# A change to a kernel

A Trainium2 kernel in raw Bass. Each change is traced through the code before it is run; then its result is given, and at the end why.

## The inputs

From the reference program:

~~~python
D_MODEL = 1024
BATCH = 1
SEQ = 128
DEPTH = 4
DEC_BATCH = 1
DEC_SEQ = 256
PAST_LEN = 128
GRID_W = 64
N_MIXERS = 3
N_LAYERS_DA = (DEPTH + 2) // 3
N_LAYERS_RWKV = (DEPTH + 1) // 3
N_LAYERS_SWA = DEPTH // 3
Q_BLOCK = 128
ROPE_BASE = 10000.0
NORM_EPS = 1e-6
D_FF = 4 * D_MODEL
NEG_INF = -1e30
DA_HEAD_DIM = 64
DA_HEADS = D_MODEL // (2 * DA_HEAD_DIM)
RWKV_HEAD = 64
RWKV_HEADS = D_MODEL // RWKV_HEAD
RWKV_DECAY_LORA = 64
RWKV_ICLR_LORA = 64
RWKV_GATE_LORA = 128
RWKV_GN_EPS = 64e-5
SWA_HEAD_DIM = 64
SWA_HEADS = D_MODEL // SWA_HEAD_DIM
SWA_KV_HEADS = SWA_HEADS // 4
SWA_GROUP = SWA_HEADS // SWA_KV_HEADS
WINDOW = 128
kernel_name = 'hybrid_diffusion_prefix_trunk_step'
f32 = jnp.float32
~~~

The reference program's inputs, by name, type and shape:

~~~text
x_prompt: float32 [1, 128, 1024]
x_sample: float32 [1, 256, 1024]
cache_da_k: float32 [1, 2, 128, 8, 128]
cache_da_v: float32 [1, 2, 128, 8, 128]
state_rwkv: float32 [1, 1, 2, 16, 64, 64]
cache_swa_k: float32 [1, 1, 128, 4, 64]
cache_swa_v: float32 [1, 1, 128, 4, 64]
c: float32 [1, 1024]
c_ctx: float32 [1024]
ada_w: float32 [4, 1024, 6144]
ada_b: float32 [4, 6144]
mlp_w1: float32 [4, 1024, 4096]
mlp_w2: float32 [4, 4096, 1024]
da_wqkv: float32 [2, 1024, 3072]
da_q_norm: float32 [2, 64]
da_k_norm: float32 [2, 64]
da_lambda: float32 [2, 4, 64]
da_subln: float32 [2, 128]
da_wo: float32 [2, 1024, 1024]
rwkv_mu: float32 [1, 6, 1024]
rwkv_wrkv: float32 [1, 3, 1024, 1024]
rwkv_w0: float32 [1, 2, 1024]
rwkv_w1: float32 [1, 2, 1024, 64]
rwkv_w2: float32 [1, 2, 64, 1024]
rwkv_a0: float32 [1, 2, 1024]
rwkv_a1: float32 [1, 2, 1024, 64]
rwkv_a2: float32 [1, 2, 64, 1024]
rwkv_g1: float32 [1, 1024, 128]
rwkv_g2: float32 [1, 128, 1024]
rwkv_k_k: float32 [1, 1024]
rwkv_k_a: float32 [1, 1024]
rwkv_r_k: float32 [1, 16, 64]
rwkv_ln_w: float32 [1, 1024]
rwkv_ln_b: float32 [1, 1024]
rwkv_wo: float32 [1, 1024, 1024]
swa_wqkv: float32 [1, 1024, 1536]
swa_q_norm: float32 [1, 64]
swa_k_norm: float32 [1, 64]
swa_sink: float32 [1, 16]
swa_wo: float32 [1, 1024, 1024]
~~~

## The kernel

This version passes the check below. Parts that the changes do not touch are left out, as marked.

~~~python
import math
from contextlib import ExitStack
import numpy as np
import concourse.bass as bass
from concourse import mybir
F32 = mybir.dt.float32
F32R = mybir.dt.float32r
ACT = mybir.ActivationFunctionType
ALU = mybir.AluOpType
AX_X = mybir.AxisListType.X
P = 128
D = 1024
KT = D // P
CTX, LAT, PAST = 128, 256, 128
TOK = CTX + LAT
# ... lines 16 to 26 left out
DECAY = math.exp(-0.5)
NEG_INF = -1e30
SCALE = HD ** -0.5
GROUPS = ((0, slice(0, CTX)), (1, slice(CTX, TOK)))
SLAB = 256
SLOTS = 4
ADA_SLOTS = 3
ADA_UNITS = 6 * D // SLAB
CONST_COLS = {}
# ... lines 36 to 89 left out
def build(nc, I, O):
    ctx = ExitStack()
    with ctx:
# ... lines 93 to 95 left out
        def sem(name):
            if name not in sems:
                sems[name] = ctx.enter_context(nc.semaphore(name))
            return sems[name]
        const = sb("const", CONST_N)
        K = {n: const[:, s] for n, s in CONST_COLS.items()}
# ... lines 102 to 108 left out
        slab = sb("slab", SLOTS, KT, SLAB)
# ... lines 110 to 119 left out
        def bank(b, *shape):
            n = int(np.prod(shape))
            v = psum[:, b, 0:n]
            return v if len(shape) == 1 else v.rearrange("p (a b) -> p a b", a=shape[0])
# ... lines 124 to 142 left out
        class Link:
# ... lines 144 to 150 left out
            def close(self):
                add(**{self.name: self.n})
# ... lines 153 to 169 left out
        def load_unit(sp, name, u):
# ... lines 171 to 174 left out
            sp.dma_start(slab[:, g % SLOTS], src(u)).then_inc(slab_ready[g % SLOTS], 16)
# ... lines 176 to 212 left out
        def ada_take(dve, layer, it):
# ... lines 214 to 216 left out
            dst = mod[:, layer, bass.ds(it * n, n), :].rearrange("p (s h) g -> p h s g", h=2)
# ... lines 218 to 227 left out
        def stat_act(act, k, squares):
            nc.scalar.activation(squares[:, k], xT[:, k], ACT.Square).then_inc(sem("sq_ready"), 1)
# ... lines 230 to 240 left out
        def norm_act(act, layer, half, out):
            norm_std(act, layer)
            act.wait_ge(sem("mod_ready"), 2 * (layer + 1))
            for k in range(KT):
                act.wait_ge(sem("xn_ready"), base("h_ready") + k + 1)
                for g, t in GROUPS:
                    ins = nc.scalar.activation(out(k, g), hT[:, k, t], ACT.Identity,
                                               scale=mod[:, layer, (3 * half + 1) * KT + k, g:g + 1],
                                               bias=mod[:, layer, 3 * half * KT + k, g:g + 1])
                ins.then_inc(sem("h_ready"), 1)
        def norm_dve(dve, link, layer=None, half=None):
# ... lines 252 to 281 left out
        def setup(following, room):
# ... lines 283 to 314 left out
            with nc.Block() as block:
# ... lines 316 to 325 left out
                def _(act):
                    for dst, s in loads:
                        act.dma_start(dst, s).then_inc(sem("rows_in"), 16)
                    for dst, s in x_loads:
                        act.dma_start(dst, s).then_inc(sem("x_in"), 16)
# ... lines 331 to 350 left out
                        nc.tensor.transpose(bank(i, n), rows[0:n, i], K["ident"][0:n, 0:n])\
# ... lines 352 to 423 left out
        def mlp(layer, following):
# ... lines 425 to 431 left out
            with nc.sbuf_tensor(f"parts{layer}", [P, 4 * KT * TOK + 6 * KT * SLAB + KT * CONDW], F32R) as parts, \
# ... lines 433 to 438 left out
                with nc.Block() as block:
                    @block.sync
                    def _(sp):
                        def quarter(i, last):
                            for r in range(UNITS):
                                if not (last and r >= SLOTS):
# ... lines 445 to 449 left out
                                    sp.dma_start(slab[:, slot], mlp_slab(layer, i + q, n)).then_inc(slab_ready[slot], 16)
# ... lines 451 to 476 left out
                                            pe.wait_ge(sem("hid_ready"), hb + k + 1 + i * KT)
# ... lines 478 to 502 left out
                    def _(act):
                        def hi(r, i):
# ... lines 505 to 507 left out
                            nc.scalar.activation(w[:, r % 2, 0], slab[:, g % SLOTS], ACT.Copy).then_inc(sem("hi_ready"), 1)
                        def hid_hi(n, i):
# ... lines 510 to 512 left out
                            nc.scalar.activation(hid[:, 0, n], hT[:, n], ACT.Square).then_inc(sem("hid_hi"), 1)
# ... lines 514 to 538 left out
                        for k in range(KT):
                            act.wait_ge(sem("h_ready"), base("h_ready") + k + 1)
                            nc.scalar.activation(h[:, 0, k], hT[:, k], ACT.Copy).then_inc(sem("h_hi"), 1)
# ... lines 542 to 555 left out
                                pool.wait_ge(sem("hid_sq"), hb + n + 1 + i * KT)
                                nc.gpsimd.tensor_tensor(hid[:, 1, n], square[:, n % 4], hid[:, 0, n].bitcast(F32), ALU.subtract)\
                                    .then_inc(sem("hid_ready"), 1)
# ... lines 559 to 569 left out
                                    dve.wait_ge(sem("hid_ready"), hb + n - 3 + i * KT)
                                nc.vector.tensor_tensor(square[:, n % 4], hT[:, n], hT[:, n], ALU.mult)\
                                    .then_inc(sem("hid_sq"), 1)
# ... lines 573 to 637 left out
        def qk_pe(pe, start, n_tiles, dst, ws):
            for n in range(n_tiles + 2):
# ... lines 640 to 656 left out
                if n >= 2:
# ... lines 658 to 660 left out
                    nc.tensor.matmul(bank(4 + m % 2, LAT), K["swap32"], dst(m)[:, CTX:TOK], start=True, stop=True)\
                        .then_inc(sem("partner"), 1)
        def qk_act(act, start, n_tiles, ws):
            runs, hb = run_after[start - 1] if start else 0, base("head_sq")
            for n in range(n_tiles + 1):
                if n < n_tiles:
                    act.wait_ge(run_done, runs + n + 1)
                    start_at(act, "head_norm", hb + n - 1)
                    nc.scalar.activation(ws["raw"][:, n % 2], bank(n % 2, TOK), ACT.Copy).then_inc(acc_taken, 1)
                    start_at(act, "head_sum", hb + n - 1)
                    act.wait_ge(acc_taken, base("acc_taken") + n + 1)
                    nc.scalar.activation(ws["sq"][:, n % 2], ws["raw"][:, n % 2], ACT.Square)\
                        .then_inc(sem("head_sq"), 1)
                if n >= 1:
# ... lines 675 to 677 left out
                    nc.scalar.activation(ws["rinv"][:, m % 2], bank(2 + m % 2, TOK), ACT.Sqrt, scale=1.0 / HD,
                                         bias=K["eps"]).then_inc(sem("head_std"), 1)
        def qk_dve(dve, link, n_tiles, dst, gain, ws):
            hb = base("head_sq")
            for n in range(n_tiles + 1):
                if n < n_tiles:
                    dve.wait_ge(sem("head_std"), hb + n + 1)
                    link(nc.vector.reciprocal(ws["rinv"][:, n % 2], ws["rinv"][:, n % 2]))
                    nc.vector.scalar_tensor_tensor(dst(n), ws["raw"][:, n % 2], gain(n), ws["rinv"][:, n % 2],
                                                   ALU.mult, ALU.mult).then_inc(sem("head_norm"), 1)
                if n >= 1:
                    m = n - 1
                    x = dst(m)[:, CTX:TOK]
                    dve.wait_ge(sem("partner"), hb + m + 1)
                    nc.vector.tensor_tensor(ws["turn"][:, m % 2], bank(4 + m % 2, LAT), K["sin"], ALU.mult)\
                        .then_inc(sem("partner_taken"), 1)
                    link(nc.vector.tensor_tensor(x, x, K["cos"], ALU.mult))
                    link(nc.vector.tensor_tensor(x, x, ws["turn"][:, m % 2], ALU.add))
        def v_pe(pe, start, units, g):
            for u in units:
                has_slab(pe, start + u)
                for t in range(TT):
                    start_at(pe, "acc_taken", base("acc_taken") + g - 1)
                    for k in range(KT):
                        mm = nc.tensor.matmul(bank(g % 2, SLAB), hT[:, k, t * P:(t + 1) * P],
                                              slab[:, (start + u) % SLOTS, k], start=k == 0, stop=k == KT - 1)
                    mm.then_inc(run_done, 1)
                    g += 1
        def v_act(act, start, units, g, v):
            runs = run_after[start - 1] if start else 0
            for i, u in enumerate(units):
                for t in range(TT):
                    act.wait_ge(run_done, runs + g + 1)
                    nc.scalar.activation(v[:, t, i * SLAB:(i + 1) * SLAB], bank(g % 2, SLAB), ACT.Copy)\
                        .then_inc(acc_taken, 1)
                    g += 1
        def turn_keys_pe(pe, kc, k, n, before):
# ... lines 715 to 717 left out
            for src, b0 in ((lambda c: kc[:, c * P:(c + 1) * P], 6), (lambda c: k[:, c, 0:CTX], 2)):
                for c in range(n):
                    mm = nc.tensor.transpose(bank(b0 + c // 4, 4, P)[:, c % 4], src(c), K["ident"])
                mm.then_inc(sem("keys_turned"), 1)
        cache_loads = [0]
        def turn_keys_act(act, k, kout, n):
            b = base("keys_turned")
            for i in range(2):
                act.wait_ge(sem("keys_turned"), b + i + 1)
                for q in range(0, n, 4):
                    m = min(4, n - q)
                    src = bank((6, 2)[i] + q // 4, m, P)
                    dst = k[:, q:q + m, TOK:TOK + PAST] if i == 0 else \
                        kout[:, q * P:(q + m) * P].rearrange("p (c t) -> p c t", c=m)
                    ins = nc.scalar.activation(dst, src, ACT.Copy)
# ... lines 733 to 737 left out
        def da(layer, following, room):
# ... lines 739 to 741 left out
            ws = {"raw": c(2, TOK), "sq": c(2, TOK), "rinv": c(2, TOK), "turn": c(2, LAT)}
# ... lines 743 to 749 left out
            def dst(n):
# ... lines 751 to 754 left out
            with nc.Block() as block:
# ... lines 756 to 763 left out
                def _(pe):
                    qk_pe(pe, start, n_tiles, dst, ws)
# ... lines 766 to 777 left out
                def _(dve):
                    link = Link(dve, "dve_step")
                    norm_dve(dve, link, layer, 0)
                    qk_dve(dve, link, n_tiles, dst, gain, ws)
                    link.close()
# ... lines 783 to 787 left out
            def keys(t):
                return (slice(0, CTX), (0,)) if t == 0 else (slice(CTX, TOK + PAST), (1, 2, 3))
            with nc.Block() as block:
                @block.tensor
                def _(pe):
                    for i in range(N + 2):
                        if i < N:
# ... lines 795 to 797 left out
                            for m in range(2):
                                r = slice(HD * m, HD * m + HD)
# ... lines 800 to 802 left out
                        if 1 <= i <= N:
# ... lines 804 to 807 left out
                            for b in range(len(vb)):
                                mm = nc.tensor.transpose(bank(4 + u % 2, TT, P)[:, b], pr[:, u % 2, b * P:(b + 1) * P],
                                                         K["ident"])
                            mm.then_inc(sem("pr_turned"), 1)
                        if i >= 2:
# ... lines 813 to 818 left out
                            for b, w in enumerate(vb):
# ... lines 820 to 824 left out
                def _(dve):
# ... lines 826 to 848 left out
                    link.close()
                @block.scalar
                def _(act):
                    for i in range(N + 2):
                        if i < N:
# ... lines 854 to 856 left out
                            for m in range(2):
                                nc.scalar.activation(probs[:, i % 2, m, 0:n], bank(2 * (i % 2) + m, n), ACT.Exp,
                                                     scale=SCALE, bias=neg[:, i % 2, 2 + m:3 + m],
                                                     accum_out=total[:, i % 2, m:m + 1]).then_inc(sem("exp_done"), 1)
                        if 1 <= i <= N:
# ... lines 862 to 865 left out
                            nc.scalar.activation(prT[:, u % 2, 0:n], bank(4 + u % 2, n), ACT.Copy)\
                                .then_inc(sem("prT_ready"), 1)
                        if i >= 2 and units[i - 2][1] == TT - 1:
                            h = units[i - 2][0]
                            act.wait_ge(sem("pv_done"), ub + i - 1)
                            nc.scalar.activation(o[:, h], bank(6 + h % 2, TOK), ACT.Copy).then_inc(sem("o_ready"), 1)
            add(unit=N, exp_done=2 * N)
            sb_ = base("o_sq")
            with nc.Block() as block:
# ... lines 875 to 878 left out
                def _(pe):
                    for h in range(KT):
                        pe.wait_ge(sem("o_sq"), sb_ + h + 1)
                        start_at(pe, "o_std", sb_ + h - 1)
                        nc.tensor.matmul(bank(2 + h % 2, TOK), K["ones"], hT[:, h], start=True, stop=True)\
# ... lines 884 to 886 left out
                def _(act):
                    for h in range(KT):
                        nc.scalar.activation(hT[:, h], o[:, h], ACT.Square).then_inc(sem("o_sq"), 1)
                    for h in range(KT):
                        act.wait_ge(sem("o_sum"), sb_ + h + 1)
                        start_at(act, "o_norm", sb_ + h - 1)
                        nc.scalar.activation(ws["rinv"][:, h % 2], bank(2 + h % 2, TOK), ACT.Sqrt, scale=1.0 / P,
                                             bias=K["eps"]).then_inc(sem("o_std"), 1)
                    wo_act(act, hT)
                @block.vector
                def _(dve):
# ... lines 898 to 903 left out
                    link.close()
# ... lines 905 to 911 left out
        def swa(layer, following, room):
# ... lines 913 to 915 left out
            ws = {"raw": c(2, TOK), "sq": c(2, TOK), "rinv": c(2, TOK), "turn": c(2, LAT)}
# ... lines 917 to 924 left out
            def dst(n):
# ... lines 926 to 929 left out
            with nc.Block() as block:
# ... lines 931 to 939 left out
                def _(pe):
                    qk_pe(pe, start, n_tiles, dst, ws)
# ... lines 942 to 945 left out
                    for i in range(2):
                        nc.tensor.matmul(bank(2 + i, TOK + PAST), K["swap64"], k[:, i], start=True, stop=True)\
                            .then_inc(sem("keys_swapped"), 1)
                @block.scalar
                def _(act):
# ... lines 951 to 958 left out
                    for i in range(2):
                        act.wait_ge(sem("keys_swapped"), i + 1)
                        nc.scalar.activation(k2[:, i], bank(2 + i, TOK + PAST), ACT.Copy)
                @block.vector
                def _(dve):
                    link = Link(dve, "dve_step")
                    norm_dve(dve, link, layer, 0)
                    qk_dve(dve, link, n_tiles, dst, gain, ws)
                    link.close()
# ... lines 968 to 974 left out
            def keys(t):
                return (slice(0, CTX), (0,)) if t == 0 else (slice(CTX, TOK + PAST), (1, 2, 3))
            with nc.Block() as block:
                @block.tensor
                def _(pe):
                    for i in range(N + 2):
                        if i < N:
# ... lines 982 to 985 left out
                            for m in range(2):
                                r = slice(HD * m, HD * m + HD)
# ... lines 988 to 991 left out
                        if 1 <= i <= N:
# ... lines 993 to 996 left out
                            for m in range(2):
                                for b in range(len(vb)):
                                    mm = nc.tensor.transpose(bank(4 + m, TT, P)[:, b],
                                                             probs[:, u % 2, m, b * P:(b + 1) * P], K["ident"])
                            mm.then_inc(sem("pr_turned"), 1)
                        if i >= 2:
# ... lines 1003 to 1009 left out
                            for m in range(2):
                                for b, w in enumerate(vb):
# ... lines 1012 to 1017 left out
                def _(dve):
# ... lines 1019 to 1049 left out
                    link.close()
                @block.scalar
                def _(act):
                    for i in range(N + 2):
                        if i < N:
# ... lines 1055 to 1058 left out
                            for m in range(2):
                                p = probs[:, i % 2, m, 0:n]
                                nc.scalar.activation(p, p, ACT.Exp, bias=x[:, 2 + m:3 + m],
                                                     accum_out=total[:, i % 2, m:m + 1]).then_inc(sem("exp_done"), 1)
                            nc.scalar.activation(total[:, i % 2, 2:4], x[:, 4:6], ACT.Exp).then_inc(sem("exp_done"), 1)
                        if 1 <= i <= N:
# ... lines 1065 to 1068 left out
                            nc.scalar.activation(prT[:, u % 2, :, 0:n], psum[:, 4:6, 0:n], ACT.Copy)\
                                .then_inc(sem("prT_ready"), 1)
                        if i >= 2 and units[i - 2][1] == TT - 1:
                            h = units[i - 2][0]
                            act.wait_ge(sem("pv_done"), ub + i - 1)
                            nc.scalar.activation(o[:, h], bank(6 + h % 2, TOK), ACT.Copy).then_inc(sem("o_ready"), 1)
# ... lines 1075 to 1091 left out
        V_MU, V_W0, V_A0, V_KK, V_KA, V_RK, V_LNW, V_LNB, V_1KA = 0, 6, 8, 10, 11, 12, 13, 14, 15
# ... lines 1093 to 1096 left out
        def step_loads(sp, j, stage_in):
# ... lines 1098 to 1100 left out
            else:
                sp.wait_ge(sem("lora"), j * 5)
            for i, w in enumerate((I["rwkv_w2"][0].rearrange("z r d -> (z r) d"),
                                   I["rwkv_a2"][0].rearrange("z r d -> (z r) d"), I["rwkv_g2"][0])):
                sp.dma_start(slab[:, 3, i, 0:P], w[:, bass.ds(j * P, P)]).then_inc(sem("l_in"), 16)
            if j:
                sp.wait_ge(sem("v_proj"), j)
            for m in (1, 0, 2):
                sp.dma_start(slab[:, m, :, 0:P],
# ... lines 1110 to 1113 left out
            for z in range(2):
                for hh in range(2):
                    r = slice(64 * hh, 64 * hh + 64)
# ... lines 1117 to 1120 left out
        def rwkv(layer, following, room):
            c = Carve(room)
            xs = c(3, KT, TOK)
            mids = c(3, TOK)
            stage_in, stage_out, S = c(2, P), c(2, P), c(2, 2, P)
# ... lines 1126 to 1129 left out
            with nc.Block() as block:
                @block.gpsimd
                def _(pool):
# ... lines 1133 to 1136 left out
                    nc.gpsimd.memset(S, 0.0)
                @block.scalar
                def _(act):
                    for i, w in enumerate((I["rwkv_w1"][0], I["rwkv_a1"][0])):
# ... lines 1141 to 1147 left out
                    for i, f in enumerate((ACT.Tanh, ACT.Copy, ACT.Sigmoid)):
                        ins = nc.scalar.activation(mids[:, i], bank(2 + i, TOK), f)
                    ins.then_inc(sem("tile_done"), 1)
                @block.vector
                def _(dve):
# ... lines 1153 to 1155 left out
                    for k in range(KT):
# ... lines 1157 to 1170 left out
                        for m in (3, 4, 5, 0, 1, 2):
                            dst = xs[:, m, k] if m < 3 else mixed[:, k % 2, m - 3]
                            for g, t in GROUPS:
                                n = t.stop - t.start
                                ins = nc.vector.scalar_tensor_tensor(
                                    dst[:, t], d[:, t], vecs[:, (V_MU + m) * KT + k:(V_MU + m) * KT + k + 1],
# ... lines 1177 to 1179 left out
                    link.close()
# ... lines 1181 to 1188 left out
                        mm.then_inc(sem("mix_used" if k < KT - 1 else "mids_done"), 1)
                @block.sync
                def _(sp):
                    step_loads(sp, 0, stage_in)
            norm_counts()
# ... lines 1194 to 1200 stand in the diff
            pp, pi = c(2, NCH, CH + 1), c(2, TOK)
            AR, bT, kTil = c(2, NCH, 2, CH), c(2, TOK), c(2, TOK)
            LB, MC = spare(2, 6, 2 * CH), spare(2, 6, 2 * CH)
            LM, T = spare(2, 6, P), c(2, 6, P)
            TTr = [slab[:, z, 0:6, P:2 * P] for z in range(2)]
            X = [slab[:, 2 + z, 0:6, P:2 * P] for z in range(2)]
# ... lines 1207 to 1221 left out
            PER = dict(raw=6, tile_done=1, lora=5, k_proj=1, r_proj=1, v_proj=1, k_in=1, rec_in=1, v_in=1, pj=1, kk_sum=1, kk_sq=1, kk_std=1, kk_max=1, v_turned=1, s0_turned=2,
# ... lines 1223 to 1225 left out
                       r_done=8, r_in=8, u_done=8, u_in=8, s_done=8, s_new=6, y_in=1, y_sum=1, mean=1, yc=1, yc_sq=1,
                       var=1, gn_std=1, bonus_in=1, bonus_sum=1, fin_turned=1, fin_ready=1, zero=1, bb=2,
                       state_in=64, state_out=64, w_in=48, l_in=48, dstep=0, pstep=0)
            class Step:
                def __init__(self, eng, j):
                    self.eng, self.j, self.made = eng, j, {}
                def wait(self, name, k, back=0):
                    v = self.j * PER[name] + (k + START.get(name, 0) - back * PER[name])
                    self.eng.wait_ge(sem(name), v)
                def inc(self, name, ins):
                    self.made[name] = self.made.get(name, 0) + 1
                    ins.then_inc(sem(name), 1)
                def link(self, name, ins):
                    self.inc(name, ins)
                    self.wait(name, self.made[name])
                def close(self):
                    for n, m in self.made.items():
                        assert m == PER[n], (n, m, PER[n])
            START = {"tile_done": 1}
            PER["dstep"], PER["pstep"] = DSTEPS, PSTEPS
# ... lines 1246 to 1248 left out
            def half(z, s):
                cp = s % 2 if z == 0 else 1 - s % 2
                return slice(CH * cp, CH * cp + CH)
            idx = [(hh, tt) for hh in range(2) for tt in range(TT)]
            with nc.Block() as block:
# ... lines 1254 to 1260 left out
                def _(pe):
                    def projections(j):
                        pe.wait_ge(sem("w_in"), 48 * (j + 1))
                        for name, m, b in (("k_proj", 1, 1), ("r_proj", 0, 5)):
                            for k in range(KT):
                                mm = nc.tensor.matmul(bank(b, TOK), slab[:, m, k, 0:P], xs[:, m, k],
# ... lines 1267 to 1271 left out
                        for t in range(TT):
                            for k in range(KT):
                                mm = nc.tensor.matmul(bank(1, TT, P)[:, t], xs[:, 2, k, t * P:(t + 1) * P],
                                                      slab[:, 2, k, 0:P], start=k == 0, stop=k == KT - 1)
                                if t == TT - 1 and k == KT - 1:
# ... lines 1277 to 1298 stand in the diff
                            st.inc("s0_turned", nc.tensor.transpose(bank((2, 6)[z], P), stage_in[:, z], K["ident"]))
                        st.wait("kk_sq", 1)
                        st.wait("v_in", 1)
                        st.inc("kk_sum", nc.tensor.matmul(bank(1, TOK), K["blocks"], sq, start=True, stop=True))
                        for t in range(TT):
                            mm = nc.tensor.transpose(bank(0, TT, P)[:, t], vtok[:, t], K["ident"])
                        st.inc("v_turned", mm)
                        for z in range(2):
                            st.wait("raw", 6)
# ... lines 1308 to 1313 left out
                            for half_, (name, src, b) in enumerate((("prod1", bT, 0), ("prod2", kTil, 2))):
                                if half_:
                                    st.wait("kt_ready", z + 1)
                                for hh in range(2):
                                    r = slice(64 * hh, 64 * hh + 64)
                                    for ch in range(NCH):
                                        q = slice(CH * (ch % 2), CH * (ch % 2) + CH)
# ... lines 1321 to 1326 left out
                        for z in range(2):
                            st.wait("lb_ready", z + 1)
                            for hh in range(2):
                                r = slice(64 * hh, 64 * hh + 64)
                                for ch in range(NCH):
                                    q = slice(CH * (ch % 2), CH * (ch % 2) + CH)
# ... lines 1333 to 1336 left out
                        for z in range(2):
                            st.wait("mc_ready", z + 1)
                            for i, src in enumerate((bT, kTil)):
                                for t in range(TT):
                                    mm = nc.tensor.transpose(bank(4 * z + 2 + i, TT, P)[:, t],
                                                             src[:, z, t * P:(t + 1) * P], K["ident"])
# ... lines 1343 to 1369 left out
                        for s in range(4):
                            for z in range(2):
                                q = half(z, s)
                                st.wait("x_ready", 9 + z)
                                if s:
                                    st.wait("s_new", S_NEW[(z, s - 1)])
                                    st.wait("r_in", 2 * (s - 1) + z + 1)
                                for stream, ch in chunks(z, s):
                                    at = stream * P
                                    nc.tensor.matmul(psum[q, 4 * z, at:at + P], AR[:, z, ch, 0], S[:, z, stream],
# ... lines 1380 to 1401 left out
                            for z in range(2):
                                q = half(z, s)
                                st.wait("u_in", 2 * s + z + 1)
                                for stream, ch in chunks(z, s):
                                    t, at = ch // 2, ch * CH
                                    nc.tensor.matmul(psum[:, 4 * z + 3, at:at + CH], S[:, z, stream], AR[:, z, ch, 1],
                                                     start=True, stop=False)
                                    for hh in range(2):
                                        r = slice(64 * hh, 64 * hh + 64)
# ... lines 1411 to 1417 left out
                                    if s < 3:
                                        a2 = stream * P
                                        nc.tensor.matmul(psum[:, 4 * z + 2, a2:a2 + P], tok[q, z, 0, t],
                                                         U[q, z, a2:a2 + P], start=True, stop=False)
                                        mm = nc.tensor.matmul(psum[:, 4 * z + 2, a2:a2 + P], tok[q, z, 1, t],
# ... lines 1423 to 1441 stand in the diff
                    def take(j, name, done, dst, b):
                        act.wait_ge(sem(done), j + 1)
                        nc.scalar.activation(dst, bank(b, TOK), ACT.Copy).then_inc(sem(name), 1)
                    def take_values(j):
                        take(j, "v_in", "v_proj", vtoks[:, j % 2].rearrange("p t c -> p (t c)"), 1)
# ... lines 1447 to 1465 stand in the diff
                                                                  scale=-DECAY))
                            st.inc("powers", nc.scalar.activation(pi[:, z], cum[:, z], ACT.Exp, scale=DECAY))
                        st.wait("kk_max", 1)
                        st.inc("kk_std", nc.scalar.activation(inv, inv, ACT.Sqrt))
# ... lines 1470 to 1475 stand in the diff
                            st.wait("tok_turned", z + 1)
                            st.inc("tok_ready", nc.scalar.activation(
                                tok[:, z].rearrange("p a t c -> p a (t c)"), psum[:, 4 * z + 2:4 * z + 4, 0:TOK], ACT.Copy))
                        for n in range(1, LEVELS):
                            for z in range(2):
# ... lines 1481 to 1484 left out
                                st.inc("x_ready", nc.scalar.activation(six(X[z]), banks(4 * z), ACT.Copy))
                        for s in range(4):
                            for z in range(2):
# ... lines 1488 to 1492 left out
                                st.inc("r_in", nc.scalar.activation(R[q, z, 0:n], psum[q, 4 * z, 0:n], ACT.Copy))
                            for z in range(2):
# ... lines 1495 to 1499 left out
                                st.inc("u_in", nc.scalar.activation(U[q, z, 0:n], psum[q, 4 * z, 2 * P:2 * P + n], ACT.Copy))
                            if j < KT - 1 and s == 1:
                                take(j + 1, "k_in", "k_proj", kT, 1)
                            if j < KT - 1 and s == 2:
                                st.wait("bonus_in", 1)
# ... lines 1505 to 1538 stand in the diff
                            st.wait("bb", z + 1)
                            st.inc("kd_ready", nc.gpsimd.tensor_tensor(kd[:, z], kT, kd[:, z], ALU.mult))
                        st.wait("rec_in", 1)
                        for z in range(2):
                            st.wait("powers", 2 * z + 1)
                            st.inc("r_ready", nc.gpsimd.tensor_tensor(AR[:, z, :, 1], own(rT), pp[:, z, :, 1 - z:CH + 1 - z],
# ... lines 1545 to 1548 left out
                        for z in range(2):
# ... lines 1550 to 1552 left out
                            st.inc("tt_ready", nc.gpsimd.tensor_tensor(TTr[z], TTr[z], over(K["ident"], 6), ALU.add))
# ... lines 1554 to 1556 left out
                                st.wait("x_done", 2 * (n - 2) + z + 1)
                                level(n, z)
                        st.link("pstep", nc.gpsimd.tensor_tensor(bonus, kd[:, 0], kd[:, 1], ALU.add))
                        st.link("pstep", nc.gpsimd.tensor_tensor(bonus, bonus, rT, ALU.mult))
                        st.inc("bonus_in", nc.gpsimd.tensor_scalar(bonus, bonus, par[:, V_RK:V_RK + 1], None, ALU.mult))
# ... lines 1562 to 1577 stand in the diff
                                                                 par[:, V_1KA:V_1KA + 1], ALU.mult, ALU.add))
                        st.wait("kk_sum", 1)
                        st.inc("kk_max", nc.vector.tensor_scalar(inv, bank(1, TOK), 1e-24, None, ALU.max))
                        st.wait("kk_std", 1)
                        link(nc.vector.reciprocal(inv, inv))
                        st.wait("k_in", 1)
                        link(nc.vector.scalar_tensor_tensor(kn, kT, par[:, V_KK:V_KK + 1], inv, ALU.mult, ALU.mult))
                        for z in range(2):
                            link(nc.vector.tensor_tensor(rate[:, z], rate[:, z], kn, ALU.mult))
                            st.wait("powers", 2 * z + 2)
                            st.inc("bt_ready", nc.vector.tensor_tensor(bT[:, z], rate[:, z], pi[:, z], ALU.mult))
# ... lines 1589 to 1593 left out
                        for z in range(2):
                            for name, dst, b, prod in (("lb_ready", LB, 0, "prod1"), ("mc_ready", MC, 2, "prod2")):
# ... lines 1596 to 1598 left out
                                st.inc(name, nc.vector.tensor_tensor(
                                    dst[:, z].rearrange("p (h t) c -> p h t c", h=2), src, m, ALU.mult))
                        for z in range(2):
# ... lines 1602 to 1607 left out
                            st.inc("t_ready", nc.vector.tensor_tensor(T[:, z], T[:, z], over(K["ident"], 6), ALU.add))
# ... lines 1609 to 1620 left out
                        for s in range(3):
                            for z in range(2):
# ... lines 1623 to 1625 left out
                                for stream, ch in cs:
                                    pc = pp[:, z, ch, end:end + 1]
                                    ins = nc.vector.scalar_tensor_tensor(fresh[:, z, stream], psum[:, 4 * z + 2, stream * P:(stream + 1) * P],
                                                                         pc, K["blocks"], ALU.mult, ALU.mult)
                                link(ins)
                                for stream, ch in cs:
                                    pc = pp[:, z, ch, end:end + 1]
                                    ins = nc.vector.scalar_tensor_tensor(S[:, z, stream], S[:, z, stream], pc, fresh[:, z, stream],
                                                                         ALU.mult, ALU.add)
                                st.inc("s_new", ins)
                        st.wait("s_done", 8)
                        st.wait("y_sum", 1)
                        st.inc("y_in", nc.vector.tensor_tensor(yT, bank(7, TOK), yT, ALU.add))
                        st.wait("mean", 1)
                        st.inc("yc", nc.vector.scalar_tensor_tensor(tmp, bank(0, TOK), -1.0 / HD, yT, ALU.mult, ALU.add))
                        st.wait("bonus_sum", 1)
# ... lines 1642 to 1647 stand in the diff
                        link(nc.vector.tensor_scalar(tmp, tmp, par[:, V_LNW:V_LNW + 1], par[:, V_LNB:V_LNB + 1],
                                                     ALU.mult, ALU.add))
                        link(nc.vector.tensor_tensor(tmp, tmp, yT, ALU.add))
# ... lines 1651 to 1656 stand in the diff
                def _(sp):
                    load_phase(sp, f"wo{layer}", following)
                @block.tensor
                def _(pe):
                    wo_pe(pe, f"wo{layer}", hT, lambda k: None, xs[:, 0])
# ... lines 1662 to 1669 left out
        def finish(room):
            carve = Carve(room)
            ytok = carve(TT, D)
            with nc.Block() as block:
                @block.tensor
                def _(pe):
                    for t in range(TT):
                        for q in range(2):
# ... lines 1678 to 1680 left out
                            for k in range(4):
                                mm = nc.tensor.transpose(bank(n % 2, 4, P)[:, k], xT[:, 4 * q + k, t * P:(t + 1) * P],
                                                         K["ident"])
# ... lines 1684 to 1691 left out
                def _(sp):
                    for t in range(TT):
                        sp.wait_ge(sem("y_taken"), 2 * (t + 1))
                        dst = O["y_prompt"][0] if t == 0 else O["y_sample"][0, (t - 1) * P:t * P]
                        sp.dma_start(dst, ytok[:, t]).then_inc(sem("out"), 16)
# ... lines 1697 to 1720 left out
def kernel(**inputs):
# ... lines 1722 to 1726 left out
    I = {n[3:]: nc.dram_tensor(n, a.shape, mybir.dt.from_np(a.dtype), kind="ExternalInput").ap()
         for n, a in arrays.items()}
    O = {n: nc.dram_tensor(f"out_{n}", s, F32, kind="ExternalOutput").ap() for n, s in OUTPUTS.items()}
# ... lines 1730 to 1732 left out
~~~

## The check

Each version is built for the chip and then run in the instruction-level simulator with its race detector on. The run must end, and the outputs must be finite and agree with the reference within bounds. A version can fail by a data race, a semaphore race, a deadlock, NaN or inf, wrong values, a read of memory that it has not written, or a refusal by the build. The simulator fills memory that was never written with NaN and refuses most reads of bytes that still belong to an earlier tile.

## Change 1, to the kernel above

~~~diff
--- before.py
+++ after.py
@@ -1194,7 +1194,7 @@
             c.at = shared
             spare = Carve(ada_slab[:, :, :, :].rearrange("p s k n -> p (s k n)"))
             rT, kT, vtoks, vT, gT, kn, bonus = c(TOK), c(TOK), c(2, TT, P), c(TOK), c(TOK), c(TOK), c(TOK)
-            par = c(16)
+            pars = c(2, 16)
             sq, inv, yT, tmp = c(TOK), c(TOK), c(TOK), c(TOK)
             decay, rate, kd = c(2, TOK), c(2, TOK), c(2, TOK)
             cum = c(2, TOK)
@@ -1277,22 +1277,25 @@
                                     mm.then_inc(sem("v_proj"), 1)
                                 if k % 3 == 2 or k == KT - 1:
                                     yield
+                    def lora(st, kinds):
+                        for i in kinds:
+                            kind, z, b = ((0, 0, 2), (0, 1, 5), (1, 0, 3), (1, 1, 6), (2, 0, 7))[i]
+                            r = slice(0, P) if kind == 2 else slice(64 * z, 64 * z + 64)
+                            st.inc("lora", nc.tensor.matmul(bank(b, TOK), slab[r, 3, kind, 0:P], mids[r, kind],
+                                                            start=True, stop=True))
                     for piece in projections(0):
                         pass
+                    st = Step(pe, 0)
+                    st.wait("tile_done", 0)
+                    st.wait("rec_in", 1)
+                    st.wait("l_in", 48)
+                    lora(st, range(5))
                     for j in range(KT):
-                        st = Step(pe, j)
                         vtok = vtoks[:, j % 2]
                         ahead = projections(j + 1) if j < KT - 1 else iter(())
                         def pieces(n):
                             for _ in range(n):
                                 next(ahead, None)
-                        st.wait("tile_done", 0)
-                        st.wait("rec_in", 1)
-                        st.wait("l_in", 48)
-                        for i, (kind, z, b) in enumerate(((0, 0, 2), (0, 1, 5), (1, 0, 3), (1, 1, 6), (2, 0, 7))):
-                            r = slice(0, P) if kind == 2 else slice(64 * z, 64 * z + 64)
-                            st.inc("lora", nc.tensor.matmul(bank(b, TOK), slab[r, 3, kind, 0:P], mids[r, kind],
-                                                            start=True, stop=True))
                         st.wait("state_in", 64)
                         for z in range(2):
                             st.wait("raw", 4)
@@ -1423,19 +1426,27 @@
                                                               vtok[q, t], start=False, stop=True)
                                 st.inc("s_done", mm)
                             pieces(3 if s == 3 else 2)
+                        nxt = Step(pe, j + 1) if j < KT - 1 else None
+                        st.wait("s_new", 6)
+                        for z in range(2):
+                            mm = nc.tensor.transpose(bank(6, 2, P)[:, z], S[:, z, 1], K["ident"])
+                        st.inc("fin_turned", mm)
                         st.wait("y_in", 1)
                         st.inc("mean", nc.tensor.matmul(bank(0, TOK), K["blocks"], yT, start=True, stop=True))
                         st.wait("bonus_in", 1)
                         st.inc("bonus_sum", nc.tensor.matmul(bank(4, TOK), K["blocks"], bonus, start=True, stop=True))
-                        st.wait("s_new", 6)
-                        for z in range(2):
-                            mm = nc.tensor.transpose(bank(2, 2, P)[:, z], S[:, z, 1], K["ident"])
-                        st.inc("fin_turned", mm)
+                        if nxt:
+                            nxt.wait("rec_in", 1)
+                            nxt.wait("l_in", 48)
+                            lora(nxt, (0, 1))
+                            nxt.wait("v_in", 1)
                         st.wait("yc_sq", 1)
-                        if j < KT - 1:
-                            pe.wait_ge(sem("v_in"), j + 2)
                         st.inc("var", nc.tensor.matmul(bank(1, TOK), K["blocks"], sq, start=True, stop=True))
+                        if nxt:
+                            st.wait("fin_ready", 1)
+                            lora(nxt, (2, 3, 4))
                         st.close()
+                        st = nxt
                 @block.scalar
                 def _(act):
                     act.wait_ge(sem("ends_one"), 1)
@@ -1447,19 +1458,22 @@
                     take(0, "k_in", "k_proj", kT, 1)
                     take(0, "rec_in", "r_proj", rT, 5)
                     take_values(0)
-                    for j in range(KT):
-                        st = Step(act, j)
-                        st.wait("tile_done", 0)
-                        st.wait("pj", 1)
-                        for i, (dst, v, b) in enumerate(((decay, V_W0, 2), (decay, V_W0, 5), (rate, V_A0, 3), (rate, V_A0, 6))):
+                    def gates(st, which):
+                        for i in which:
+                            dst, v, b = ((decay, V_W0, 2), (decay, V_W0, 5), (rate, V_A0, 3), (rate, V_A0, 6))[i]
                             z = i % 2
                             st.wait("lora", i + 1)
                             st.inc("raw", nc.scalar.activation(dst[:, z], bank(b, TOK), ACT.Sigmoid,
-                                                               bias=par[:, v + z:v + z + 1]))
+                                                               bias=pars[:, st.j % 2, v + z:v + z + 1]))
+                    def key_squares(st):
                         st.wait("k_in", 1)
-                        st.inc("kk_sq", nc.scalar.activation(sq, kT, ACT.Square, scale=par[:, V_KK:V_KK + 1]))
-                        st.wait("lora", 5)
-                        st.inc("raw", nc.scalar.activation(gT, bank(7, TOK), ACT.Copy))
+                        st.inc("kk_sq", nc.scalar.activation(sq, kT, ACT.Square,
+                                                             scale=pars[:, st.j % 2, V_KK:V_KK + 1]))
+                    st = Step(act, 0)
+                    st.wait("pj", 1)
+                    gates(st, range(4))
+                    key_squares(st)
+                    for j in range(KT):
                         for z in range(2):
                             st.wait("scan", z + 1)
                             st.inc("powers", nc.scalar.activation(pp[:, z, :, 1 - z:CH + 1 - z], own(cum[:, z]), ACT.Exp,
@@ -1470,6 +1484,9 @@
                         for z in range(2):
                             st.wait("s0_turned", z + 1)
                             st.inc("s0_ready", nc.scalar.activation(S[:, z, 0], bank((2, 6)[z], P), ACT.Copy))
+                        st.wait("lora", 5)
+                        st.wait("tile_done", 0)
+                        st.inc("raw", nc.scalar.activation(gT, bank(7, TOK), ACT.Copy))
                         st.wait("v_turned", 1)
                         st.inc("raw", nc.scalar.activation(vT, bank(0, TOK), ACT.Copy))
                         for z in range(2):
@@ -1505,34 +1522,46 @@
                                 take(j + 1, "rec_in", "r_proj", rT, 5)
                         st.wait("s_done", 8)
                         st.inc("y_sum", nc.scalar.activation(yT, bank(3, TOK), ACT.Copy))
-                        if j < KT - 1:
+                        st.wait("fin_turned", 1)
+                        if j:
+                            act.wait_ge(sem("state_out"), j * 64)
+                        st.inc("fin_ready", nc.scalar.activation(stage_out.rearrange("p z c -> p (z c)"), bank(6, 2 * P),
+                                                                 ACT.Copy))
+                        nxt = Step(act, j + 1) if j < KT - 1 else None
+                        if nxt:
                             take_values(j + 1)
                         st.wait("yc", 1)
                         st.inc("yc_sq", nc.scalar.activation(sq, tmp, ACT.Square))
-                        st.wait("fin_turned", 1)
-                        st.inc("fin_ready", nc.scalar.activation(stage_out.rearrange("p z c -> p (z c)"), bank(2, 2 * P),
-                                                                 ACT.Copy))
+                        if nxt:
+                            nxt.wait("pj", 1)
+                            gates(nxt, (0, 1))
                         st.wait("var", 1)
                         st.inc("gn_std", nc.scalar.activation(inv, bank(1, TOK), ACT.Sqrt, scale=1.0 / HD,
                                                               bias=K["gn_eps"]))
-                        st.close()
+                        if nxt:
+                            gates(nxt, (2, 3))
+                            key_squares(nxt)
                         act.wait_ge(sem("fin_ready"), j + 1)
                         for z in range(2):
                             for hh in range(2):
                                 r = slice(64 * hh, 64 * hh + 64)
                                 act.dma_start(flat3(O["new_state_rwkv"][0, 0, z, bass.ds(j * 2 + hh, 1)]),
                                               stage_out[r, z, r]).then_inc(sem("state_out"), 16)
-                        act.wait_ge(sem("state_out"), j * 64 + 64)
+                        st.close()
+                        st = nxt
                 @block.gpsimd
                 def _(pool):
                     nc.gpsimd.memset(pp, 1.0).then_inc(sem("ends_one"), 1)
                     vec3 = vecs[:, :].rearrange("p (v k) -> p v k", k=KT)
                     for j in range(KT):
                         st = Step(pool, j)
-                        st.wait("tile_done", 0)
+                        par = pars[:, j % 2]
+                        st.wait("tile_done", 0, back=min(j, 1))
                         st.link("pstep", nc.gpsimd.tensor_copy(par[:, 0:15], vec3[:, :, bass.ds(j, 1)].rearrange("p v k -> p (v k)")))
                         st.inc("pj", nc.gpsimd.tensor_scalar(par[:, V_1KA:V_1KA + 1], par[:, V_KA:V_KA + 1], -1.0, 1.0,
                                                              ALU.mult, ALU.add))
+                        if j:
+                            st.wait("fin_turned", 1, back=1)
                         st.inc("zero", nc.gpsimd.memset(S[:, :, 1], 0.0))
                         st.wait("k_in", 1)
                         for z in range(2):
@@ -1562,16 +1591,19 @@
                         st.close()
                 @block.vector
                 def _(dve):
-                    for j in range(KT):
-                        st = Step(dve, j)
-                        def link(ins):
-                            st.link("dstep", ins)
-                        st.wait("pj", 1)
+                    def scans(st):
                         for z in range(2):
                             st.wait("raw", z + 1)
                             rev = slice(None) if z == 0 else slice(None, None, -1)
                             st.inc("scan", nc.vector.tensor_tensor_scan(cum[:, z, rev], K["restart"], decay[:, z, rev], 0.0,
                                                                         ALU.mult, ALU.add))
+                    st = Step(dve, 0)
+                    scans(st)
+                    for j in range(KT):
+                        par = pars[:, j % 2]
+                        def link(ins):
+                            st.link("dstep", ins)
+                        st.wait("pj", 1)
                         for z in range(2):
                             st.wait("raw", 3 + z)
                             st.inc("bb", nc.vector.tensor_scalar(kd[:, z], rate[:, z], par[:, V_KA:V_KA + 1],
@@ -1642,6 +1674,9 @@
                         st.wait("raw", 6)
                         st.wait("yc", 1)
                         link(nc.vector.tensor_tensor(yT, bank(4, TOK), vT, ALU.mult))
+                        nxt = Step(dve, j + 1) if j < KT - 1 else None
+                        if nxt:
+                            scans(nxt)
                         st.wait("gn_std", 1)
                         link(nc.vector.reciprocal(inv, inv))
                         link(nc.vector.tensor_tensor(tmp, tmp, inv, ALU.mult))
@@ -1651,6 +1686,7 @@
                         st.wait("fin_ready", 1)
                         st.inc("tile_done", nc.vector.tensor_tensor(flat(hT[:, bass.ds(j, 1), :]), tmp, gT, ALU.mult))
                         st.close()
+                        st = nxt
             stored["state_out"] = 64 * KT
             with nc.Block() as block:
                 @block.sync
~~~

### Trace

1. The hunks in order.
 - `par = c(16)` becomes `pars = c(2, 16)`: 64 more bytes per partition.
 - PE head: `lora(st, kinds)` writes banks 2, 5, 3, 6, 7. Step 0's five run before the loop, and the per-step block goes.
 - PE tail: `fin_turned` moves from bank 2 to bank 6 and ahead of `mean`. `lora(nxt, (0, 1))` stands before `var`, and `lora(nxt, (2, 3, 4))` after it.
 - ACT head: `gates` (decay, rate) and `key_squares` (sq) become functions, and step 0 runs before the loop.
 - ACT middle: the `gT` copy from bank 7 follows `s0_ready`, behind `tile_done`.
 - ACT tail: `fin_ready` moves earlier, behind `state_out >= j*64`. Next-step gates and squares are added, and the closing `state_out` wait goes.
 - Pool: `par = pars[:, j % 2]`, `tile_done` with `back=min(j, 1)`, and a new `fin_turned` wait before `zero`.
 - DVE: `scans` (cum) becomes a function; scans of step j+1 run in step j's tail.

2. `pars`: is a half rewritten while it is read? The wait value is `j*PER + (k + START - back*PER)`, with START 1 for `tile_done`. Pool needs 1 at j=0, 1 at j=1, 4 at j=4 and 7 at j=7. For j=4 that means steps 0 to 2 are finished, and step 2 was the last user of half 0. DVE's last read (`V_LNW`, `V_LNB`) precedes that `tile_done`. ACT's gates and squares of step 2 precede it through `raw` and `kk_sq`. ACT reads the new half only after `pj`; DVE keeps `st.wait("pj", 1)`. Column 15 is written by the `pj` instruction and columns 0 to 14 by the linked copy. Closed.

3. Pool now runs up to a step early, so its other writes need checking. `memset(S[:, :, 1], 0.0)` at step j waits `fin_turned >= j`, the previous step's transpose. PE issues that after `s_new` 6 and after all state matmuls, and the Trainium skill's TensorE page says matmuls complete in program order, so all earlier PE reads of S are done. The `kd` product waits for `bb`, produced by DVE in the new step. `AR[:, z, :, 1]` waits for `powers`, which ACT makes only after `s_done` 8 of the old step, so PE has read AR. The bonus operations are later still. Closed.

4. PE tail banks, tested at j=0, then j=6.
 - Bank 6: the last reader is DVE's `fresh` at s=2, z=1. `st.wait("s_new", 6)` covers it before the transposes.
 - Bank 2 for lora 0: the last reader is `fresh` at z=0, under the same wait.
 - Bank 5 for lora 1: the r projection of j+1 sits there, and `nxt.wait("rec_in", 1)` needs j+2, so ACT has copied it to rT.
 - Bank 1 for `var`: `nxt.wait("v_in", 1)` needs j+2, identical to the removed `pe.wait_ge(sem("v_in"), j + 2)`.
 - Banks 3, 6, 7 for lora 2 to 4: `y_sum` (bank 3) precedes `fin_ready` (bank 6) on ACT's strict FIFO, and PE waits `fin_ready`. DVE's read of bank 7 is `y_in`, already waited for.
 At j=7 `nxt` is None and none of the lora calls run. Closed.

5. The removed PE `tile_done` wait held back the next step's bank writes. Which bank is still read at that point? `bonus_sum` in bank 4 is read by DVE just before `scans(nxt)`, and bank 0 by `yc`.
 - `s0_turned` writes banks 2 and 6, after `raw` 4, when the gates have read banks 2, 5, 3 and 6.
 - `kk_sum` writes bank 1 after `kk_sq`. On ACT that follows `gn_std`, the reader of bank 1.
 - `v_turned` writes bank 0; PE already waited `yc_sq`, hence `yc`.
 - The products can reach bank 4 and bank 7 only after `st.wait("raw", 6)`. `raw` 5 and 6 follow ACT's new `tile_done` wait, so DVE has read bank 4 and ACT has read bank 7.
 The relocated wait does the job.

6. SBUF written early by ACT and DVE.
 - decay for j+1 is written after `yc`, when DVE's scans of step j are long done.
 - rate is written after `var`, behind DVE's `bt_ready` reads.
 - sq: `key_squares(nxt)` overwrites it after `st.wait("var", 1)`, so PE has read it; it also orders the earlier ACT write.
 - cum: `scans(nxt)` overwrites it. The readers are ACT's four `powers`, and DVE waited `powers` 2 and 4 before `bt_ready`.
 - pp and pi: the next `powers` follow ACT's `s_done` and `fin_turned` waits, and the latter carries `s_new` 6 for DVE's `pc` reads.
 - gT and vT: the step j `tile_done` product reads gT, and bank 4 times vT reads vT; both next writes stand behind ACT's `tile_done` wait.
 - S stream 0: `s0_ready` follows the old state matmuls.
 Closed.

7. Is there a cycle in the tail? PE: `fin_turned`, `mean`, `bonus_sum`, lora 0 and 1, `v_in`, `var`, `fin_ready`, lora 2 to 4. ACT: `y_sum`, `fin_ready`, values, `yc_sq`, gates 0 and 1, `gn_std`, gates 2 and 3, squares. DVE: `y_in`, `yc`, bank 4 product, scans, then `gn_std` and `tile_done`.
 Lora 0 needs `l_in` 48*(j+2). Those loads wait `lora` 5*(j+1), complete before or within the head of step j. Gates need `pj` of j+1; Pool gets there after its bonus work with `tile_done >= j+1`, met by step j-1's product. `pj` precedes the `zero` wait. Each arrow points back to something already issuable. Then `scan` frees ACT's next `powers`; `raw` 4 frees PE, whose `kk_sum` frees DVE; DVE completes `tile_done` without any of ACT's next-step work. No cycle.

8. Counts: ACT `raw` is 4 gates plus gT plus vT = 6. PE `lora` is 2 + 3 = 5, with 5 up front for step 0. DVE `scan` is 2 per step and `fin_ready` 1. `close()` for j precedes `st = nxt`, and each Step object carries its own increments. DVE's `link` reads the current `st`, rebound only at the end. The assertions hold.

9. stage_out: does a rewrite meet an unfinished store? For j=1 the copy waits `state_out` 64, for j=7 it waits 448, and each step adds four stores of 16. All earlier stores are complete and no later ones are issued, so the wait value is unambiguous. Each store follows ACT's `fin_ready` wait, hence reads landed bytes.

10. The last trip differs: the wait for 512 at the end of j=7 is gone. Four stores may still read stage_out when the Block closes. What later reuses those bytes? The printed wo block uses `hT` and `xs[:, 0]`, and stage_out lies beyond xs and mids in the carve. A later phase may reuse the room. `stored["state_out"] = 64 * KT` records exactly 512, but the lines that consume `stored` are left out. The printed lines show neither an overlapping write nor a missing wait, so this remains a risk rather than a finding.

11. Operands: `pars[:, st.j % 2, v + z:v + z + 1]` is a [P, 1] scalar in SBUF, legal for ACT, and `pars[:, j % 2]` is a [P, 16] view. The transposes into `bank(6, 2, P)` take 256 fp32 columns, within one bank. Growth is 64 bytes.

12. The riskiest new access is reuse of bank 4 and gT before the old step's DVE tail ends; ACT's `tile_done` wait ahead of `raw` 5, with PE's `raw` 6, closes it. The remaining doubt is a data race on the last stage_out stores, dependent on unseen waits. The forecast is a pass.

Verdict before the run: it passes the check (chance of passing: 70 in 100).

### Result

The version failed with a data race.

~~~text
RaceCondition: Single-core race (core 0)
WRITE(parts1) without proper synchronization with prior op READ(room_1) that updates state_out to 464, but this WRITE only waited on state_out >= 448. The prior op is SDMA packets on HWDGE queue of Activation (qActDynamicHW) engines 0,1,2,3,4,5,6,7,8,9,10,11,12,13,14,15 (#65 on engine 0).
Prior Instruction I-10300 : ACT DMACopy wait:S[fin_ready]>=8 out=[dt.float32@out_new_state_rwkv_set+57344:[[64, 64], [1, 64]]] in=[dt.float32@room_1_set+10624:[[27004, 64], [1, 64]]] queue=qActDynamicHW mode=Copy oob_is_err=True cce_op=AluOpType.bypass single_packet=False ant_dge_precooked=False  update:S[state_out]+=16
Current Instruction I-13655 :  PL TensorTensor wait:S[hid_sq]>=R[Pool_tmp_13651] out=[dt.float32r@parts1_set+10368:[[24928, 128], [1, 384]]] in=[dt.float32@room_mlp1_set+1408:[[1792, 128], [1, 384]], dt.float32@parts1_set+7296:[[24928, 128], [1, 384]]] op=AluOpType.subtract  update:S[hid_ready]++1
~~~

## Trying a fix

Step 10 found it: the last ACT store group still reads stage_out in room_1 when the Block closes. Its first store lifts state_out from 448 to 464; Pool's subtraction into parts1 has only 448 behind it. The deleted closing wait supplied 512. One wait after ACT's loop restores that.

~~~diff
--- before.py
+++ after.py
@@ -1550,4 +1550,5 @@
                         st.close()
                         st = nxt
+                    act.wait_ge(sem("state_out"), 64 * KT)
                 @block.gpsimd
                 def _(pool):
~~~

ACT reaches the Block's end only after all eight groups of four stores, 512 in all, so the later writer of parts1 inherits their completion. The value is the full total, with no later increment to confuse it, and the stores depend on nothing behind the wait, so no deadlock arises. The overlap inside the loop stays. Remaining risk: a later race or wrong values that the stopped run had not yet reached. Chance of passing: 91 in 100.

The patched version passed the check.

The run confirms that ordering the final stores before the Block ends removes the reported race; the patched version was not run on a chip. It cures the fault. ACT's end of the Block gives up running ahead of its final stores, as before the change; the waits inside the loop keep the change's overlap. In the forecast, "512 in all" counts increments: there are 32 stores. No other printed place needs the same mend.

## Why change 1 failed

The deciding rule is the Trainium skill's DMA page: only the full semaphore count means a transfer has finished. Before the change, `act.wait_ge(sem("state_out"), j * 64 + 64)` closed each step, the last included. On a chip a late store could likewise send MLP data into `new_state_rwkv`; the long work between makes that unlikely, but nothing orders it.

The trace in hindsight. Step 10 went wrong in its judgement. It named the missing wait and then set it aside: "The printed lines show neither an overlapping write nor a missing wait". The deleted line is the missing wait, and `with nc.sbuf_tensor(f"parts{layer}", ...)` is the scoped later buffer. Step 12 rested partly on unseen waits. Step 7 also gave one false reason: "DVE completes `tile_done` without any of ACT's next-step work". In DVE's tail `scans(nxt)` stands before the `gn_std` wait and waits for `raw` 1 and 2 of the next step, which ACT's `gates(nxt, (0, 1))` makes. Those gates come before ACT's `var` wait, so there is still no cycle there.

A space sum would have pointed to reuse. `parts` takes at least 24576 × 4 = 98304 bytes per partition; `slab` 32768, `xT` and `hT` 12288 each: 155648 in all. Of about 212992 usable, 57344 remain. The printed carve for `xs`, `mids`, both stages and `S` takes 45568, and the tensors from `rT` to `cum`, `pars` included, 30848 more. If `c.at = shared` starts the second group past the first (likely; the line that sets `shared` is left out), the room cannot stay beside `parts`. The message settles it: its row step of 27004 floats makes `room_1` 108016 bytes per partition. Step 9 is right for rewrites inside the loop only. No second fault was named, and the patched version showed none.

To carry over. When a change turns a wait after each step's DMA stores into a wait before the next reuse, check that something still waits for the last step's stores before a later phase writes over their source.
